# Earlier and finer prefetch of the first two experts' weights at the end of the projection stream, with router scratch moved out of the way

A Trainium2 kernel in raw Bass, reviewed for correctness before it was run.

## The reference

~~~python
import jax, jax.numpy as jnp
from jax import lax
import numpy as np
D_MODEL = 2048
BATCH = 1
SEQ = 256
DEPTH = 1
MEM_LEN = 256
MLA_HEADS = 8
MLA_NOPE_DIM = 128
MLA_ROPE_DIM = 64
MLA_QK_DIM = MLA_NOPE_DIM + MLA_ROPE_DIM
MLA_V_DIM = 128
MLA_Q_RANK = 512
MLA_KV_RANK = 256
SB_HEADS = 8
SB_HEAD_DIM = 128
MLA_OUT = MLA_HEADS * MLA_V_DIM
SB_OUT = SB_HEADS * SB_HEAD_DIM
D_MIX = MLA_OUT + SB_OUT
IN_SPLITS = (MLA_Q_RANK,
             MLA_Q_RANK + MLA_KV_RANK,
             MLA_Q_RANK + MLA_KV_RANK + MLA_ROPE_DIM,
             MLA_Q_RANK + MLA_KV_RANK + MLA_ROPE_DIM + SB_OUT,
             MLA_Q_RANK + MLA_KV_RANK + MLA_ROPE_DIM + 2 * SB_OUT)
IN_COLS = MLA_Q_RANK + MLA_KV_RANK + MLA_ROPE_DIM + 3 * SB_OUT
MEM_HEADS = 4
MEM_HEAD_DIM = 128
N_GROUPS = 4
EXPERTS_PER_GROUP = 8
N_EXPERTS = N_GROUPS * EXPERTS_PER_GROUP
TOP_K = 2
D_EXPERT = 512
Q_BLOCK = 128
ROPE_THETA = 10000.0
EPS = 1e-6
kernel_name = "hymba_mla_stickbreaking_hiermoe_block"
def rms_norm(x, g):
    xf = x.astype(jnp.float32)
    y = xf * lax.rsqrt(jnp.mean(xf * xf, axis=-1, keepdims=True) + EPS)
    return (y * g.astype(jnp.float32)).astype(x.dtype)
def rotary_tables(positions):
    inv_freq = ROPE_THETA ** (-jnp.arange(0, MLA_ROPE_DIM, 2, dtype=jnp.float32) / MLA_ROPE_DIM)
    ang = positions.astype(jnp.float32)[..., None] * inv_freq
    return jnp.cos(ang), jnp.sin(ang)
def apply_rope(x, cos, sin):
    x1, x2 = jnp.split(x.astype(jnp.float32), 2, axis=-1)
    return jnp.concatenate([x1 * cos - x2 * sin, x2 * cos + x1 * sin], axis=-1).astype(x.dtype)
def to_blocks(t):
    b, s, h, d = t.shape
    return t.reshape(b, s // Q_BLOCK, Q_BLOCK, h, d).transpose(1, 0, 3, 2, 4)
def from_blocks(o):
    nb, b, h, blk, d = o.shape
    return o.transpose(1, 0, 3, 2, 4).reshape(b, nb * blk, h, d)
def mla_attention(q, k, v):
    s_len = q.shape[1]
    scale = MLA_QK_DIM ** -0.5
    k_pos = jnp.arange(s_len)
    def block(args):
        q_blk, bi = args
        s = jnp.einsum('bhqd,bkhd->bhqk', q_blk, k).astype(jnp.float32) * scale
        q_pos = bi * Q_BLOCK + jnp.arange(Q_BLOCK)
        mask = k_pos[None, :] <= q_pos[:, None]
        p = jax.nn.softmax(jnp.where(mask, s, -jnp.inf), axis=-1).astype(v.dtype)
        return jnp.einsum('bhqk,bkhd->bhqd', p, v)
    o = lax.map(block, (to_blocks(q), jnp.arange(s_len // Q_BLOCK)))
    return from_blocks(o)
def stick_breaking_attention(q, k, v):
    s_len = q.shape[1]
    scale = SB_HEAD_DIM ** -0.5
    k_pos = jnp.arange(s_len)
    def block(args):
        q_blk, bi = args
        z = jnp.einsum('bhqd,bkhd->bhqk', q_blk, k).astype(jnp.float32) * scale
        q_pos = bi * Q_BLOCK + jnp.arange(Q_BLOCK)
        mask = k_pos[None, :] < q_pos[:, None]
        log_beta = jax.nn.log_sigmoid(z)
        log_1m = jnp.where(mask, jax.nn.log_sigmoid(-z), 0.0)
        later = lax.cumsum(log_1m, axis=3, reverse=True) - log_1m
        a = jnp.where(mask, jnp.exp(log_beta + later), 0.0).astype(v.dtype)
        return jnp.einsum('bhqk,bkhd->bhqd', a, v)
    o = lax.map(block, (to_blocks(q), jnp.arange(s_len // Q_BLOCK)))
    return from_blocks(o)
def memory_cross_attention(h, mem_n, w_q, w_kv, w_o):
    b, s, _ = h.shape
    m = mem_n.shape[1]
    q = (h @ w_q).reshape(b, s, MEM_HEADS, MEM_HEAD_DIM)
    kv = (mem_n @ w_kv).reshape(b, m, 2, MEM_HEADS, MEM_HEAD_DIM)
    k, v = kv[:, :, 0], kv[:, :, 1]
    sc = jnp.einsum('bshd,bmhd->bhsm', q, k).astype(jnp.float32) * (MEM_HEAD_DIM ** -0.5)
    p = jax.nn.softmax(sc, axis=-1).astype(v.dtype)
    o = jnp.einsum('bhsm,bmhd->bshd', p, v).reshape(b, s, MEM_HEADS * MEM_HEAD_DIM)
    return o @ w_o
def hierarchical_moe(h, w_group, b_group, w_expert_router, b_expert, w_gate, w_up, w_down):
    b, s, d = h.shape
    t = h.reshape(b * s, d)
    group_prob = jax.nn.softmax((t @ w_group).astype(jnp.float32) + b_group.astype(jnp.float32), axis=-1)
    p_g, g_idx = lax.top_k(group_prob, 1)
    exp_logits = ((t @ w_expert_router).astype(jnp.float32) + b_expert.astype(jnp.float32)
                  ).reshape(-1, N_GROUPS, EXPERTS_PER_GROUP)
    sel_logits = jnp.einsum('tg,tge->te', jax.nn.one_hot(g_idx[:, 0], N_GROUPS, dtype=jnp.float32), exp_logits)
    p_e, e_idx = lax.top_k(jax.nn.softmax(sel_logits, axis=-1), TOP_K)
    p_e = p_e / jnp.sum(p_e, axis=-1, keepdims=True)
    gates = p_g * p_e
    expert_id = g_idx * EXPERTS_PER_GROUP + e_idx
    combine = jnp.einsum('tk,tke->te', gates,
                         jax.nn.one_hot(expert_id, N_EXPERTS, dtype=jnp.float32)).astype(h.dtype)
    a = jnp.einsum('td,edf->tef', t, w_gate)
    u = jnp.einsum('td,edf->tef', t, w_up)
    act = jax.nn.silu(a) * u * combine[:, :, None]
    y = jnp.einsum('tef,efd->td', act, w_down)
    return y.reshape(b, s, d)
def setup_inputs(seed: int = 0) -> dict:
    key = jax.random.key(seed)
    ks = jax.random.split(key, 26)
    f32 = jnp.float32
    L = DEPTH
    def w(k, shape, fan_in):
        return jax.random.normal(k, shape, f32) * (fan_in ** -0.5)
    def gain(k, shape):
        return 1.0 + 0.02 * jax.random.normal(k, shape, f32)
    return {
        "x": jax.random.normal(ks[0], (BATCH, SEQ, D_MODEL), f32),
        "mem": jax.random.normal(ks[1], (BATCH, MEM_LEN, D_MODEL), f32),
        "positions": jnp.broadcast_to(jnp.arange(SEQ, dtype=jnp.int32), (BATCH, SEQ)),
        "norm_mix": gain(ks[2], (L, D_MODEL)),
        "w_in": w(ks[3], (L, D_MODEL, IN_COLS), D_MODEL),
        "norm_q_lat": gain(ks[4], (L, MLA_Q_RANK)),
        "w_q_b": w(ks[5], (L, MLA_Q_RANK, MLA_HEADS * MLA_QK_DIM), MLA_Q_RANK),
        "norm_kv_lat": gain(ks[6], (L, MLA_KV_RANK)),
        "w_kv_b": w(ks[7], (L, MLA_KV_RANK, MLA_HEADS * (MLA_NOPE_DIM + MLA_V_DIM)), MLA_KV_RANK),
        "norm_mla_out": gain(ks[8], (L, MLA_OUT)),
        "norm_sb_out": gain(ks[9], (L, SB_OUT)),
        "w_out": w(ks[10], (L, D_MIX, D_MODEL), D_MIX),
        "norm_mem_x": gain(ks[11], (L, D_MODEL)),
        "norm_mem_src": gain(ks[12], (L, D_MODEL)),
        "w_mem_q": w(ks[13], (L, D_MODEL, MEM_HEADS * MEM_HEAD_DIM), D_MODEL),
        "w_mem_kv": w(ks[14], (L, D_MODEL, 2 * MEM_HEADS * MEM_HEAD_DIM), D_MODEL),
        "w_mem_o": w(ks[15], (L, MEM_HEADS * MEM_HEAD_DIM, D_MODEL), MEM_HEADS * MEM_HEAD_DIM),
        "norm_ffn": gain(ks[16], (L, D_MODEL)),
        "w_group": w(ks[17], (L, D_MODEL, N_GROUPS), D_MODEL),
        "b_group": 0.01 * jax.random.normal(ks[18], (L, N_GROUPS), f32),
        "w_expert_router": w(ks[19], (L, D_MODEL, N_EXPERTS), D_MODEL),
        "b_expert": 0.01 * jax.random.normal(ks[20], (L, N_EXPERTS), f32),
        "w_gate": w(ks[21], (L, N_EXPERTS, D_MODEL, D_EXPERT), D_MODEL),
        "w_up": w(ks[22], (L, N_EXPERTS, D_MODEL, D_EXPERT), D_MODEL),
        "w_down": w(ks[23], (L, N_EXPERTS, D_EXPERT, D_MODEL), D_EXPERT),
        "norm_final": gain(ks[24], (D_MODEL,)),
    }
def reference(x, mem, positions, norm_mix, w_in, norm_q_lat, w_q_b, norm_kv_lat, w_kv_b,
              norm_mla_out, norm_sb_out, w_out, norm_mem_x, norm_mem_src, w_mem_q, w_mem_kv,
              w_mem_o, norm_ffn, w_group, b_group, w_expert_router, b_expert, w_gate, w_up,
              w_down, norm_final):
    b, s, _ = x.shape
    cos, sin = rotary_tables(positions)
    for l in range(DEPTH):
        h = rms_norm(x, norm_mix[l])
        proj = h @ w_in[l]
        c_q, c_kv, k_pe, q_sb, k_sb, v_sb = jnp.split(proj, IN_SPLITS, axis=-1)
        q = (rms_norm(c_q, norm_q_lat[l]) @ w_q_b[l]).reshape(b, s, MLA_HEADS, MLA_QK_DIM)
        q_nope, q_pe = q[..., :MLA_NOPE_DIM], q[..., MLA_NOPE_DIM:]
        kv = (rms_norm(c_kv, norm_kv_lat[l]) @ w_kv_b[l]).reshape(b, s, MLA_HEADS, MLA_NOPE_DIM + MLA_V_DIM)
        k_nope, v_mla = kv[..., :MLA_NOPE_DIM], kv[..., MLA_NOPE_DIM:]
        q_pe = apply_rope(q_pe, cos[:, :, None, :], sin[:, :, None, :])
        k_pe = apply_rope(k_pe, cos, sin)
        q_mla = jnp.concatenate([q_nope, q_pe], axis=-1)
        k_mla = jnp.concatenate(
            [k_nope, jnp.broadcast_to(k_pe[:, :, None, :], (b, s, MLA_HEADS, MLA_ROPE_DIM))], axis=-1)
        o_mla = mla_attention(q_mla, k_mla, v_mla).reshape(b, s, MLA_OUT)
        o_sb = stick_breaking_attention(q_sb.reshape(b, s, SB_HEADS, SB_HEAD_DIM),
                                        k_sb.reshape(b, s, SB_HEADS, SB_HEAD_DIM),
                                        v_sb.reshape(b, s, SB_HEADS, SB_HEAD_DIM)).reshape(b, s, SB_OUT)
        mixed = jnp.concatenate([rms_norm(o_mla, norm_mla_out[l]), rms_norm(o_sb, norm_sb_out[l])], axis=-1)
        x = x + mixed @ w_out[l]
        mem_n = rms_norm(mem, norm_mem_src[l])
        x = x + memory_cross_attention(rms_norm(x, norm_mem_x[l]), mem_n, w_mem_q[l], w_mem_kv[l], w_mem_o[l])
        x = x + hierarchical_moe(rms_norm(x, norm_ffn[l]), w_group[l], b_group[l], w_expert_router[l],
                                 b_expert[l], w_gate[l], w_up[l], w_down[l])
    return rms_norm(x, norm_final)
_drawn_inputs = setup_inputs
def setup_inputs(seed=0):
    import zlib
    import numpy as np
    out = dict(_drawn_inputs(seed))
    spreads = {}
    factors = {'norm_q_lat': 3.866,
     'norm_kv_lat': 2.902,
     'norm_mla_out': 4.56,
     'norm_sb_out': 3.082,
     'norm_mem_x': 8.0,
     'norm_mem_src': 8.0,
     'norm_ffn': 2.733,
     'b_group': 4.755,
     'b_expert': 4.191,
     'norm_final': 2.841}
    for name, (base, spread) in spreads.items():
        noise = np.random.default_rng([zlib.crc32(name.encode()), seed]).standard_normal(out[name].shape)
        drawn = base * np.exp(spread * noise) if base else spread * noise
        out[name] = __import__('jax').numpy.asarray(drawn.astype(out[name].dtype))
    for name, factor in factors.items():
        out[name] = (out[name] * factor).astype(out[name].dtype)
    return out
~~~

## The kernel before

This version passed the check below.

Parts that the change does not touch are left out, as marked.

~~~python
from contextlib import ExitStack
import concourse.bass as bass
from concourse import mybir
F32 = mybir.dt.float32
F32R = mybir.dt.float32r
I32 = mybir.dt.int32
U32 = mybir.dt.uint32
ALU = mybir.AluOpType
ACT = mybir.ActivationFunctionType
AX = mybir.AxisListType.X
P = 128
SEQ, D = 256, 2048
TT = SEQ // P
KD = D // P
Q_RANK, KV_RANK, ROPE = 512, 256, 64
HEADS, HD = 8, 128
MEM_HEADS = 4
GROUPS, PER_GROUP = 4, 8
EXPERTS = GROUPS * PER_GROUP
FE = 512
SLOTS = 32
NJ = P // SLOTS
MAX_PASSES = SEQ // SLOTS
REFILL = [(0, 2), (2, 4), (4, 8), (8, 16)]
FIRST_GU, SECOND_GU = 16 * 10, 16 * 7
AHEAD = 3
PASS_ROWS = EXPERTS * SLOTS
EPS = 1e-6
SC_MLA = float(HD + ROPE) ** -0.5
SC_SB = float(HD) ** -0.5
BLK = 3 * P
RING = 4
BY_GAIN = 3
LAST_BANKS = [[0, 1, 2, 3], [5, 6, 4, 7]]
X_PARTS = 4
OUT_IN_HEAD = {4: (0,), 5: (1,), 6: (2,), 7: (3, 4)}
MIX_TURNS = [(2,), (3, 4), (5,), (6,), (7,), (), (), ()]
UK = 2
UN = 512
Q_LAT, KV_LAT, SB_Q, SB_K, SB_V, Q_PE, Q_NOPE, K_NOPE, V_MLA = 0, 1, 2, 4, 6, 8, 9, 11, 13
MEM_K, MEM_V, W_OUT, MEM_Q, MEM_O, CHUNKS = 15, 16, 17, 25, 26, 30
def chunk_tiles(c):
    if Q_PE <= c < K_NOPE:
        return Q_RANK // P
    if K_NOPE <= c < MEM_K:
        return KV_RANK // P
    if W_OUT <= c < MEM_Q:
        return HEADS
    return MEM_HEADS if c >= MEM_O else KD
def chunk_cols(c):
    return KV_RANK + ROPE if c == KV_LAT else UN
UNITS = []
for _c in range(CHUNKS):
    if _c == W_OUT:
        UNITS += [(_c + g, i) for i0, i1 in ((0, 3), (3, 4)) for g in range(2) for i in range(i0, i1)]
    elif _c != W_OUT + 1:
        UNITS += [(_c, i) for i in range(chunk_tiles(_c) // UK)]
POS = {unit: n for n, unit in enumerate(UNITS)}
START = [POS[(c, 0)] for c in range(CHUNKS)]
DONE = [POS[(c, chunk_tiles(c) // UK - 1)] + 1 for c in range(CHUNKS)]
EARLY_AT = [START[W_OUT + 2] + 4 + 2 * n for n in range(12)] + [START[MEM_Q] + 5 + n for n in range(4)]
LATENT = [(c, i) for c in range(Q_PE, MEM_K) for i in range(chunk_tiles(c) // UK)]
MEM_UNITS = [(c, i) for c in (MEM_K, MEM_V) for i in range(KD // UK)]
OUT_PAIRS = [0, 1, 4, 2, 5, 6, 3, 7]
TURNED = [SB_Q, SB_Q + 1, SB_K, SB_K + 1, KV_LAT, Q_PE, MEM_K, MEM_Q]
STANDING = [Q_NOPE, Q_NOPE + 1, K_NOPE, K_NOPE + 1]
BY_VECTOR = list(range(W_OUT, MEM_Q)) + list(range(MEM_O, CHUNKS))
SPLITS = [("mix", KD), ("q", 4), ("kv", 2), ("mem", KD), ("memx", KD)]
# ... lines 69 to 73 left out
SPLIT_K = dict(SPLITS)
SPLIT_BANK = []
# ... lines 76 to 81 left out
def layer(nc, x, mem, positions, norm_mix, w_in, norm_q_lat, w_q_b, norm_kv_lat, w_kv_b,
# ... lines 83 to 87 left out
    def S(name):
        if name not in sems:
            sems[name] = ctx.enter_context(nc.semaphore(name))
        return sems[name]
    with ctx:
# ... lines 93 to 159 left out
        mem_junk = place("mem_junk", [P, D], offset=km_at)
        mem_sb = place("mem_sb", [P, TT, D], offset=o_at)
        cq_hi = place("cq_hi", [P, 4, SEQ], F32R, offset=k_at)
        cq_lo = place("cq_lo", [P, 4, SEQ], F32R, offset=k_at + 4096)
        ckv_hi = place("ckv_hi", [P, 2, SEQ], F32R, offset=at[0])
        ckv_lo = place("ckv_lo", [P, 2, SEQ], F32R, offset=at[0] + 2048)
        gu = [place("gu0", [P, 2, KD, FE], offset=e_at),
              place("gu1", [P, 2, KD, FE], offset=w_at)]
        down = place("down", [P, NJ, D], offset=a_hi_at)
        at[0] = max(at[0], e_at + 5 * 16 * 1024)
        a2_hi = place("a2_hi", [P, KD, SEQ], F32R, offset=e_at)
        a2_lo = place("a2_lo", [P, KD, SEQ], F32R, offset=e_at + 16 * 1024)
        at[0] -= (Q_RANK + KV_RANK + ROPE) * TT * 4 - 1024
        p_mla = place("p_mla", [P, 2, BLK])
        pt_mla = place("pt_mla", [P, BLK])
        sb_e = place("sb_e", [P, BLK])
        sb_l = place("sb_l", [P, BLK])
        sb_b = place("sb_b", [P, 2, BLK])
        sb_m = place("sb_m", [P, BLK])
        row_m = place("row_m", [P, HEADS, TT])
        row_n = place("row_n", [P, HEADS, TT])
        row_s = place("row_s", [P, HEADS, TT])
        row_r = place("row_r", [P, HEADS, TT])
        pm = place("pm", [P, 2, 2, SEQ], offset=a_hi_at + 12 * 1024)
        pmt = place("pmt", [P, 2, 2, 2, P], offset=a_hi_at + 4096)
        mrow = place("mrow", [P, 4, MEM_HEADS, TT], offset=a_hi_at + 8192)
        memo_lo = place("memo_lo", [P, MEM_HEADS, SEQ], F32R, offset=w_at + 52 * 1024)
        h_t = place("h_t", [P, 2, 4, SEQ], offset=a_hi_at + 4096)
        end_at = e_at + 80 * 1024
        junk1 = place("junk1", [P, UN], offset=end_at + 6144)
        junk2 = place("junk2", [P, UN], offset=a_hi_at + 12 * 1024)
        w_r = place("w_r", [P, KD, 64], offset=end_at)
        b_r = place("b_r", [P, 36], offset=end_at + 4096)
        rt = place("rt", [P, 800], offset=end_at + 4288)
        top_i = place("top_i", [P, 2, TT, 8], U32, offset=end_at + 7488)
        parts = place("parts", [P, SEQ], offset=a_hi_at + 14 * 1024)
        both = place("both", [P, 36], offset=a_hi_at + 15 * 1024)
        xe = place("xe", [P, KD, SLOTS], offset=end_at)
        xe_raw = place("xe_raw", [P, KD, SLOTS], offset=end_at + 2048)
        y_sb = place("y_sb", [P, UN], offset=end_at + 4096)
        comb_0 = place("comb_0", [P, TT, SLOTS], offset=g_nat_at)
        hot = place("hot", [P, TT, SLOTS], offset=g_nat_at + 256)
        hot_f = place("hot_f", [P, 2, TT, SLOTS], offset=above_at)
        comb_t = place("comb_t", [P, TT, P], offset=mla_mask_at)
        act_t = place("act_t", [P, P], offset=mla_mask_at + 1024)
        comb = place("comb", [P, TT, NJ, SLOTS], offset=end_at + 6144)
        sg = place("sg", [P, P], offset=end_at + 6144 + 1024)
        act = place("act", [P, P], offset=end_at + 6144 + 1536)
        g_fin = place("g_fin", [P, D], offset=e_at)
        g_row = place("g_row", [1, D // 2], offset=e_at + 8192)
        squares = place("squares", [P, UN], offset=w_at)
        squares_v = place("squares_v", [P, UN], offset=w_at + 2048)
        x_gain = place("x_gain", [P, BY_GAIN, UN], offset=w_at + 4096)
        x_sum = place("x_sum", [P, TT, D], offset=e_at + 64 * 1024)
        down_first = place("down_first", [P, 2, D], offset=e_at + 64 * 1024)
        ps = [ctx.enter_context(nc.psum_tensor(f"ps{i}", [P, 512], F32)) for i in range(8)]
        first_turns = [ps[4][:, 0:SEQ], ps[2][:, 0:SEQ]]
        def unit_src(c, i):
            rows = slice(i * UK * P, (i + 1) * UK * P)
            def cols(w, n0, n=UN):
                return w[0, rows, n0:n0 + n].rearrange("(k p) n -> p k n", p=P)
            def headed(w, width, h0, nh, lo, hi):
                return w[0, rows, h0 * width:(h0 + nh) * width].rearrange(
                    "(k p) (h c) -> p k h c", p=P, c=width)[:, :, :, lo:hi]
            if MEM_K <= c <= MEM_V:
                return [cols(w_mem_kv, (c - MEM_K) * UN)]
            if c < Q_PE:
                n0 = {Q_LAT: 0, KV_LAT: Q_RANK}.get(c, Q_RANK + KV_RANK + ROPE + (c - SB_Q) * UN)
# ... lines 228 to 265 left out
        def turn_free(m):
            if m < bank0[KV_LAT]:
                return m - 3
            return m - 1 if m < bank0[MEM_K] else bank0[MEM_K]
        def standing_dst(c):
            h0 = 4 * (c - (Q_NOPE if c < K_NOPE else K_NOPE))
            return (q_t if c < K_NOPE else k_t)[:, h0:h0 + 4, :]
        def acc_bank(c):
            if c in (MEM_K, MEM_V):
                return 2
            return 2 * ((c - W_OUT) % 2) if c >= W_OUT else 2 * (c % 2)
        def bank_user(c):
            return {MEM_K: V_MLA, MEM_V: MEM_K, W_OUT: V_MLA + 1, W_OUT + 1: MEM_V}.get(c, c - 2)
        SS_MEM, SS_X, SS_Q, SS_KV, SS_A, SS_B, SS_X1, SS_X2, = range(0, 16, 2)
        block = ctx.enter_context(nc.Block())
        @block.sync
        def _(sp):
            def load_small():
# ... lines 284 to 286 left out
                    sp.dma_start(g_nat[r0:r0 + rows, :], gain[0].rearrange("(k p) -> k p", p=P)
                                 ).then_inc(S("gains_loaded"), 16)
                for t in range(TT):
                    sp.dma_start(pos_i[:, t:t + 1], positions[0, t * P:(t + 1) * P].rearrange(
                        "(p a) -> p a", a=1)).then_inc(S("pos_loaded"), 16)
                sp.dma_start(g_ffn[:, :], norm_ffn[0].rearrange("(p k) -> p k", k=KD)).then_inc(
                    S("ffn_gain_loaded"), 16)
            def load_piece(e, m, k0, k1):
                w = (w_gate, w_up)[m][0, e].rearrange("(p k) f -> p (k f)", k=KD)
                sp.dma_start(gu[e % 2][:, m, k0:k1, :].rearrange("p k f -> p (k f)"),
                             w[:, k0 * FE:k1 * FE]).then_inc(S(f"gu_loaded{e % 2}"), 16)
            def early_piece(n):
                if n == 0:
                    sp.wait_ge(S("split_turned"), SPLIT0["memx"] // 2)
                    sp.wait_ge(S("out_lo"), KD)
                    sp.wait_ge(S("sums_made"), 1)
                if n < 8:
                    load_piece(0, 1, 2 * n, 2 * n + 2)
                else:
                    j, side = divmod(n - 8, 2)
                    if j == 2 and side == 0:
                        sp.wait_ge(S("w_used"), START[MEM_Q])
                    cols = slice(side * D // 2, (side + 1) * D // 2)
                    sp.dma_start((down_first if j < 2 else down)[:, j, cols],
                                 w_down[0, 0].rearrange("(p j) d -> p j d", j=NJ)[:, j, cols]).then_inc(
                                     S("first_down_loaded"), 16)
            def x_part(n):
                cols = slice(n * D // X_PARTS, (n + 1) * D // X_PARTS)
                sp.dma_start(x_res[:, :, cols], x[0, :, cols].rearrange("(t p) d -> p t d", p=P)
                             ).then_inc(S(f"x_loaded{n}"), 16)
            for u, (c, i) in enumerate(UNITS):
                if u == 0:
                    x_part(0)
                if u == RING:
                    load_small()
                if u >= RING:
                    sp.wait_ge(S("w_split"), u - RING + 1)
                dst = w_raw[:, u % RING, :, 0:chunk_cols(c)]
                (src,) = unit_src(c, i)
                if len(src.shape) == 4:
                    for k in range(UK):
                        sp.dma_start(dst[:, k, :].rearrange("p (h c) -> p h c", h=src.shape[2]),
                                     src[:, k]).then_inc(S(f"w_loaded{u % RING}"), 16)
                else:
                    sp.dma_start(dst, src).then_inc(S(f"w_loaded{u % RING}"), 16)
                if 0 < u < X_PARTS:
                    x_part(u)
                if u in EARLY_AT:
                    early_piece(EARLY_AT.index(u))
            def load_gate_up(e, side, used, sides=(0, 1)):
                sp.wait_ge(S("gu_used1"), used)
                for m in sides:
                    w = (w_gate, w_up)[m][0, e].rearrange("(p k) f -> p (k f)", k=KD)
                    sp.dma_start(gu[side][:, m].rearrange("p k f -> p (k f)"), w).then_inc(
                        S(f"gu_loaded{side}"), 16)
            def load_down(e, used, half=None):
                wd = w_down[0, e].rearrange("(p j) d -> p (j d)", j=NJ)
                cols = slice(0, NJ * D) if half is None else slice(half * 2 * D, (half + 1) * 2 * D)
                if used is not None:
                    sp.wait_ge(S("down_used"), used)
                sp.dma_start(down[:, :, :].rearrange("p j d -> p (j d)")[:, cols], wd[:, cols]).then_inc(
                    S("down_loaded"), 16)
            sp.wait_ge(S("w_used"), START[MEM_O])
            load_piece(0, 0, KD // 2, KD)
            sp.wait_ge(S("mem_scored"), 4)
            load_piece(0, 0, 0, KD // 2)
            sp.wait_ge(S("mem_o"), 4)
            load_piece(1, 1, 12, 16)
            sp.wait_ge(S("w_split"), len(UNITS))
            load_piece(1, 0, 0, 8)
            sp.wait_ge(S("w_used"), len(UNITS) - 2)
            load_piece(1, 0, 12, 16)
            load_piece(1, 1, 4, 8)
            sp.wait_ge(S("w_used"), len(UNITS))
            load_piece(1, 0, 8, 12)
            load_piece(1, 1, 0, 4)
            load_piece(1, 1, 8, 12)
            sp.wait_ge(S("rstd"), 7)
            sp.wait_ge(S("logits_summed"), 1)
            load_down(1, None, half=0)
            for n, (k0, k1) in enumerate(REFILL):
                if k1 < KD // 2:
                    sp.wait_ge(S("first_used"), n + 1)
                else:
                    sp.wait_ge(S(f"gu_used{k1 // KD}"), 1)
                for m in range(2):
                    load_piece(2, m, k0, k1)
            load_down(1, 1, half=1)
            load_gate_up(AHEAD, AHEAD % 2, AHEAD - 1, sides=(0,))
            load_down(AHEAD - 1, AHEAD - 1)
            load_gate_up(AHEAD, AHEAD % 2, AHEAD - 1, sides=(1,))
            load_down(AHEAD, AHEAD)
            with sp.Fori(0, (EXPERTS - AHEAD - 3) // 2) as i:
                for m in range(2):
                    e = 2 * i + AHEAD + 1 + m
                    load_gate_up(e, (AHEAD + 1 + m) % 2, 2 * i + AHEAD + m)
                    load_down(e, 2 * i + AHEAD + 1 + m)
            load_gate_up(EXPERTS - 2, 0, EXPERTS - 3)
            load_down(EXPERTS - 2, EXPERTS - 2)
            sp.wait_ge(S("routed"), 1)
            total = sp.value_load(n_iter[0:1, 0:1], min_val=EXPERTS, max_val=MAX_PASSES * EXPERTS)
            with sp.If(total > EXPERTS):
                with sp.Fori(EXPERTS - 1, total - 1, EXPERTS) as before_:
                    with sp.Fori(0, EXPERTS // 2) as i:
                        odd = (2 * i + EXPERTS - 1) % EXPERTS
                        load_gate_up(odd, 1, before_ + 2 * i - 1)
                        load_down(odd, before_ + 2 * i)
                        load_gate_up(2 * i, 0, before_ + 2 * i)
                        load_down(2 * i, before_ + 2 * i + 1)
            total_1 = sp.value_load(n_iter[0:1, 1:2], min_val=EXPERTS - 1,
                                    max_val=MAX_PASSES * EXPERTS - 1)
# ... lines 398 to 408 left out
            for half in range(2):
                cols = slice(half * D // 2, (half + 1) * D // 2)
                wd = w_down[0, EXPERTS - 1].rearrange("(p j) d -> p j d", j=NJ)
                for j in range(NJ):
                    sp.dma_start(down[:, j, cols], wd[:, j, cols]).then_inc(
                        S(f"last_down{half}{j // 2}"), 16)
            sp.wait_ge(S("gu_used1"), total_1)
# ... lines 416 to 429 left out
        def _(pe):
# ... lines 431 to 444 left out
            def project_units(c, units, a0=0, hi=a_hi, lo=a_lo):
                kn, n = chunk_tiles(c), chunk_cols(c)
                acc = [ps[acc_bank(c) + t] for t in range(TT)]
                for i in units:
# ... lines 449 to 451 left out
                    pe.wait_ge(S("w_rounded"), u + 1)
                    pe.wait_ge(S("w_split"), u + 1)
                    for j in range(UK):
                        k = i * UK + j
                        for t in range(TT):
# ... lines 457 to 461 left out
                            mm = pe.matmul(acc[t][:, 0:n], xl, wh, start=False, stop=(k == kn - 1))
                    mm.then_inc(S("w_used"), 1)
            def project_standing(c, i, hi, lo):
                kn, u, parts = chunk_tiles(c), START[c], DONE[c] - START[c]
                if i == 0:
                    pe.wait_ge(*chunk_out(bank_user(c)))
                    pe.wait_ge(S("w_rounded"), DONE[c])
                    pe.wait_ge(S("w_split"), DONE[c])
                for f in range(4 * i // parts, 4 * (i + 1) // parts):
                    out_f = ps[acc_bank(c) + f // 2][:, f % 2 * SEQ:(f % 2 + 1) * SEQ]
# ... lines 472 to 478 left out
                if i == parts - 1:
                    mm.then_inc(S("w_used"), parts)
            def keep_running(bank, n):
                for _ in range(n):
# ... lines 483 to 485 left out
            def turn(c):
# ... lines 487 to 491 left out
                for b in range(1 if c == KV_LAT else 2):
# ... lines 493 to 496 left out
                    for i in range(1 if c == KV_LAT else 2):
                        for t in range(TT):
                            f = 2 * b + i
                            mm = pe.transpose(bank[:, i * SEQ + t * P:i * SEQ + (t + 1) * P],
                                              nat[:, j % 2, t, f * P:(f + 1) * P], ident[:, :])
                    mm.then_inc(S("turned"), 1)
            pe.wait_ge(S("ident_made"), 1)
            pe.wait_ge(S("mix_gain_loaded"), 16)
# ... lines 505 to 517 left out
            def project_first():
                for k in range(UK):
                    pe.wait_ge(S("split_lo"), k + 1)
                    pe.wait_ge(*((S("first_split"), 1) if k == 0 else (S("w_split"), 1)))
                    for t in range(TT):
                        xh, xl = a_hi[:, k, t * P:(t + 1) * P], a_lo[:, k, t * P:(t + 1) * P]
                        pe.matmul(ps[t][:, :], xh, w_hi[:, 0, k, :], start=(k == 0), stop=False)
                        pe.matmul(ps[t][:, :], xh, w_lo[:, 0, k, :], start=False, stop=False)
                        mm = pe.matmul(ps[t][:, :], xl, w_hi[:, 0, k, :], start=False, stop=False)
                mm.then_inc(S("w_used"), 1)
            for i in range(KD // UK):
                if i == 0:
# ... lines 530 to 540 left out
            for c in range(KV_LAT, Q_PE):
# ... lines 542 to 544 left out
                if c == SB_K + 1:
                    pe.wait_ge(S("turn_copied"), bank0[SB_K])
                    pe.wait_ge(S("latent_scaled"), 2)
                    split_turn("kv", c_kv)
# ... lines 549 to 554 left out
                if c == SB_K:
                    pe.wait_ge(S("turn_copied"), bank0[SB_Q + 1])
                    pe.wait_ge(S("latent_scaled"), 1)
                    split_turn("q", c_q)
            turn(KV_LAT)
            pe.wait_ge(S("turn_copied"), bank0[KV_LAT])
            pe.wait_ge(S("mem_loaded"), 16)
            for n, (c, i) in enumerate(LATENT):
# ... lines 563 to 623 left out
            project_units(MEM_K, [0])
            pe.wait_ge(S("turn_copied"), bank0[MEM_K])
            scores(0)
            pe.wait_ge(S("split_lo"), SPLIT0["mem"] + KD)
# ... lines 628 to 661 left out
            for q in range(1, D // UN):
                project(W_OUT + 2 * q)
                pe.wait_ge(*chunk_out(W_OUT + 2 * q - 1))
                pe.wait_ge(S("turn_copied"), bank0[MEM_K] + 2)
                if q == 1:
                    pe.wait_ge(S("sums_made"), 1)
# ... lines 668 to 674 left out
            def project_tile(c, i, t, hi, lo):
# ... lines 676 to 678 left out
                pe.wait_ge(S("w_rounded"), u + 1)
                pe.wait_ge(S("w_split"), u + 1)
                for j in range(UK):
                    k = i * UK + j
# ... lines 683 to 687 left out
                if t == TT - 1:
                    mm.then_inc(S("w_used"), 1)
                return mm
            def turn_queries(t):
                pe.wait_ge(S(f"queries_copied{t}"), 1)
                for f in range(MEM_HEADS):
                    mm = pe.transpose(ps[5 + t][:, f * P:(f + 1) * P],
                                      nat[:, 1, t, f * P:(f + 1) * P], ident[:, :])
                mm.then_inc(S("turned"), 1)
            def mem_scores(t):
                pe.wait_ge(S("turn_copied"), bank0[MEM_Q] + t + 1)
                for p in range(2):
                    for i in range(2):
                        h = 2 * p + i
                        mm = pe.matmul(ps[2 - 2 * t + p][:, i * SEQ:(i + 1) * SEQ],
                                       qm_t[:, h, t * P:(t + 1) * P], km_t[:, h, :], start=True, stop=True)
                    mm.then_inc(S("mem_scored"), 1)
            def mem_turn(t, p):
                n = 2 * t + p
# ... lines 707 to 714 left out
            def mem_values(t, p):
                pe.wait_ge(S("mem_pt"), 2 * t + p + 1)
                for i in range(2):
                    h = 2 * p + i
                    for m in range(2):
                        mm = pe.matmul(ps[5 + t][:, h * P:(h + 1) * P], v_mem[:, m, h * HD:(h + 1) * HD],
                                       pmt[:, p, i, m, :], start=(m == 0), stop=(m == 1))
                mm.then_inc(S("mem_o"), 1)
            for i in (4, 5):
                project_tile(MEM_Q, i, 0, a2_hi, a2_lo)
# ... lines 725 to 845 left out
            def gate_up(b, side, loads, first=False):
                if b == 0:
                    if first:
                        pe.wait_ge(S("gu_loaded0"), FIRST_GU)
                    elif side == 0:
                        pe.wait_ge(S("gu_loaded0"), 32 * loads + FIRST_GU + 32 * len(REFILL) - 64)
                    else:
                        pe.wait_ge(S("gu_loaded1"), 32 * loads + SECOND_GU - 32)
                for kk in range(KD // 2):
                    k = b * (KD // 2) + kk
                    if first and k == REFILL[1][1]:
                        rank_all()
                    for j in range(NJ):
                        mm = pe.matmul(
                            ps[5][j * SLOTS:(j + 1) * SLOTS, 0:2 * P].rearrange(
# ... lines 861 to 869 left out
            def expert(n, side, loads, m=None):
                for b in range(2):
                    if m is not None:
                        if b == 0:
                            pe.wait_ge(S("y_copied"), n)
                        else:
                            pe.wait_ge(S("y_added"), TT * m + 1)
                        for g in range(NJ):
                            mm = combine(b, g)
                        mm.then_inc(S("combined"), 1)
                    if m is None:
                        pe.wait_ge(*((S("half_ready"), 1) if b == 0 else (S("xe_ready"), 1)))
                    elif b == 0:
                        pe.wait_ge(S("xe_ready"), n + 1)
                        pe.wait_ge(S("act_ready"), n)
                    gate_up(b, side, loads, first=m is None)
                gather(n + 1)
                pe.wait_ge(S("comb_ready"), TT * (n + 1))
                if m is not None:
                    pe.wait_ge(S("bank6_copied"), n)
                for t in range(TT):
                    mm = pe.transpose(ps[6][:, t * P:(t + 1) * P],
                                      comb[:, t].rearrange("p g s -> p (g s)"), ident[:, :])
                mm.then_inc(S("bank6_turned"), 1)
                pe.wait_ge(S("act_turned"), n + 1)
                if m is not None:
                    pe.wait_ge(S("y_copied"), n)
                project_down(n, first=m is None)
                if m is not None:
                    pe.wait_ge(S("y_added"), TT * m + TT)
            def project_down(n, first=False):
                if first:
                    pe.wait_ge(S("first_down_loaded"), 16 * 2 * NJ)
                else:
                    pe.wait_ge(S("down_loaded"), 16 * (n + 1))
                for j in range(NJ):
                    w = down_first if first and j < 2 else down
                    for g in range(NJ):
                        mm = pe.matmul(ps[7][g * SLOTS:(g + 1) * SLOTS, :],
                                       act_t[:, j * SLOTS:(j + 1) * SLOTS],
                                       w[:, j, g * UN:(g + 1) * UN],
                                       start=(j == 0), stop=(j == NJ - 1))
                mm.then_inc(S("down_used"), 1)
            def last_expert(n, m):
                def residual(t, g):
                    pe.matmul(ps[LAST_BANKS[t][g]][:, :], ident[:, :], x_sum[:, t, g * UN:(g + 1) * UN],
                              start=True, stop=False)
                def gate_up_part(part, k0, k1):
                    pe.wait_ge(S(f"last_loaded{part}"), 32)
                    for k in range(k0, k1):
                        for j in range(NJ):
                            mm = pe.matmul(
                                ps[5][j * SLOTS:(j + 1) * SLOTS, 0:2 * P].rearrange(
                                    "s (m f) -> s m f", m=2),
                                xe[:, k, :], gu[1][:, :, k, j * P:(j + 1) * P],
                                start=(k == 0), stop=(k == KD - 1))
                    return mm
                def down_half(half, bank):
                    for jj in range(2):
                        pe.wait_ge(S(f"last_down{half}{jj}"), 32)
                        for q in range(2):
                            for b in range(2):
                                rows = slice((2 * q + b) * SLOTS, (2 * q + b + 1) * SLOTS)
                                j, n0 = 2 * jj + b, (2 * half + q) * UN
                                mm = pe.matmul(ps[bank][rows, :], act_t[:, j * SLOTS:(j + 1) * SLOTS],
                                               down[:, j, n0:n0 + UN], start=(jj == 0), stop=(jj == 1))
                    mm.then_inc(S("last_down_made"), 1)
                def combine_half(half, t):
# ... lines 938 to 947 left out
                def combine_tile(t):
                    for g in range(NJ):
                        mm = combine(t, g)
                    mm.then_inc(S("combined"), 1)
# ... lines 952 to 994 left out
        def _(sc):
            done = [0]
            def rounded(upto):
                for u in range(done[0], min(upto, len(UNITS))):
# ... lines 999 to 1003 left out
                    if u >= RING:
                        sc.wait_ge(S("w_used"), u - RING + 1)
                    sc.activation(w_hi[:, u % RING, :, 0:n], w_raw[:, u % RING, :, 0:n],
                                  ACT.Copy).then_inc(S("w_rounded"), 1)
# ... lines 1008 to 1016 left out
            def split_head(name, g0, used=0, a0=0, hi=a_hi, k_from=0, k_to=None):
                k0, kn = SPLIT0[name], SPLIT_K[name]
                if used:
                    sc.wait_ge(S("w_used"), used)
                for k in range(k_from, kn if k_to is None else k_to):
                    b = (k0 + k) // 2
# ... lines 1023 to 1027 left out
            def out_head(n):
                p = OUT_PAIRS[n]
                sc.wait_ge(S("w_used"), POS[(MEM_V, p)] + 1)
                sc.wait_ge(S("o_copied"), 2 * (p % 4) + 2)
                for i in range(2):
# ... lines 1033 to 1035 left out
            def chunk_copy(c, dst, col=None):
                sc.wait_ge(S("w_used"), DONE[c])
                for t in range(TT):
                    ins = sc.activation(dst(t), ps[acc_bank(c) + t][:, 0:chunk_cols(c)], ACT.Copy,
                                        scale=1.0 if col is None else rstd[:, col + t:col + t + 1])
                ins.then_inc(S("chunk_copied"), 1)
            def to_nat(c, col):
                j = TURNED.index(c)
                if j >= 2:
                    sc.wait_ge(S("turned"), bank0[TURNED[j - 1]])
                chunk_copy(c, lambda t: nat[:, j % 2, t, :], col)
            def x_squares(q, chunk_junk, tiles=range(TT)):
# ... lines 1048 to 1110 left out
            for n, (c, i) in enumerate(LATENT):
# ... lines 1112 to 1118 left out
                elif c in STANDING:
                    sc.wait_ge(S("w_used"), DONE[c])
                    for b in range(2):
                        ins = sc.activation(standing_dst(c)[:, 2 * b:2 * b + 2, :].rearrange("p h t -> p (h t)"),
# ... lines 1123 to 1212 left out
            def mem_pt(t, p):
                n = 2 * t + p
                sc.wait_ge(S("mem_pturned"), n + 1)
                if n >= 2:
                    sc.wait_ge(S("mem_o"), n - 1)
                sc.activation(pmt[:, p].rearrange("q i m t -> q (i m t)"), ps[4 + 3 * p][:, :],
                              ACT.Copy).then_inc(S("mem_pt"), 1)
            def memo_high(t):
                sc.wait_ge(S("mem_o"), 2 * t + 2)
                sc.activation(a_hi[:, 0:MEM_HEADS, t * P:(t + 1) * P],
                              ps[5 + t][:, :].rearrange("p (h t) -> p h t", h=MEM_HEADS),
# ... lines 1224 to 1250 left out
            for t in range(TT):
                sc.wait_ge(S("logits"), 4 + t)
                sc.activation(parts[:, t * P:(t + 1) * P], ps[6 + t][:, 0:P], ACT.Copy).then_inc(
                    S("logits_copied"), 1)
            sc.wait_ge(S("logits_ready"), 1)
# ... lines 1256 to 1319 left out
        def _(ve):
# ... lines 1321 to 1352 left out
            def copy_turned(c):
                dst = None if c == KV_LAT else turned_dst(c)
                for b in range(1 if c == KV_LAT else 2):
                    m = bank0[c] + b
                    ve.wait_ge(S("turned"), m + 1)
                    if c == KV_LAT:
                        ve.wait_ge(S("kpe_cleared"), 1)
# ... lines 1360 to 1385 left out
            for k in range(UK):
# ... lines 1387 to 1392 left out
                ve.tensor_tensor(w_lo[:, 0, k, :], w_raw[:, 0, k, :], w_hi[:, 0, k, :],
                                 ALU.subtract).then_inc(S("first_split" if k == 0 else "w_split"), 1)
            done[0] = 1
            for kk in range(1, KD // 2):
# ... lines 1397 to 1426 left out
            for c in range(Q_LAT, Q_PE):
# ... lines 1428 to 1430 left out
                if SB_Q <= c - 1 < SB_V:
# ... lines 1432 to 1434 left out
                    if c - 1 == SB_K + 1:
                        j = TURNED.index(KV_LAT)
                        ve.wait_ge(S("rope_ready"), 1)
                        ve.wait_ge(S("turned"), bank0[SB_K + 1])
                        ve.wait_ge(*chunk_out(KV_LAT))
                        kn = nat[:, j % 2]
# ... lines 1441 to 1446 left out
            for n, (c, i) in enumerate(LATENT):
# ... lines 1448 to 1457 left out
                if (c, i) == (Q_NOPE + 1, 0):
                    copy_turned(Q_PE)
            ve.wait_ge(S("w_used"), START[MEM_K])
            for i in range(HEADS + 1):
                if i >= 1:
# ... lines 1463 to 1518 left out
            def add_chunk(c, n0):
                ve.wait_ge(S("w_used"), DONE[c])
                for t in range(TT):
                    xs = x_res[:, t, n0:n0 + UN]
                    ins = ve.tensor_tensor(xs, ps[acc_bank(c) + t][:, :], xs, ALU.add)
                ins.then_inc(S("chunk_added"), 1)
            def add_heads(c):
                q, g = divmod(c - W_OUT, 2)
                col = (SS_A, SS_B)[g]
                ve.wait_ge(S("w_used"), DONE[c])
                for t in range(TT):
                    xs = x_res[:, t, q * UN:(q + 1) * UN]
# ... lines 1531 to 1560 left out
            def queries_turned(t):
                m = bank0[MEM_Q] + t
                ve.wait_ge(S("turned"), m + 1)
                ve.tensor_copy(qm_t[:, 0:MEM_HEADS, t * P:(t + 1) * P],
                               ps[5 + t][:, :].rearrange("p (h t) -> p h t", h=MEM_HEADS)).then_inc(
                                   S("turn_copied"), 1)
            def mem_max(t, p):
                ve.wait_ge(S("mem_scored"), 2 * t + p + 1)
                heads = slice(2 * p, 2 * p + 2)
                link(ve.tensor_reduce(mrow[:, 0, heads, t:t + 1],
# ... lines 1571 to 1592 left out
            mem_scale(0, 1)
            ve.wait_ge(S("w_used"), START[MEM_O])
            ve.tensor_scalar(nat[:, 1, 1, :], ps[acc_bank(MEM_Q) + 1][:, :],
                             rstd[:, SS_X1 + 1:SS_X1 + 2], None, ALU.mult).then_inc(
# ... lines 1597 to 1622 left out
            for q in range(2):
                if q == 0:
                    split_w(DONE[MEM_O] + RING - 1)
                ve.wait_ge(S("w_used"), DONE[MEM_O + q])
                add_tile(MEM_O + q, 1).then_inc(S("chunk_added"), 1)
                if q == 0:
# ... lines 1629 to 1633 left out
            def last_copy(t):
                ve.wait_ge(S("last_turned"), t + 1)
                ve.wait_ge(S("logits"), 2)
                ve.tensor_tensor(h_t[:, 1, :, t * P:(t + 1) * P],
                                 ps[4 + t][:, :].rearrange("p (i t) -> p i t", i=4),
                                 g_t[:, 82:86].rearrange("p (i a) -> p i a", a=1).to_broadcast([P, 4, P]),
                                 ALU.mult).then_inc(S("last_copied"), 1)
            ve.tensor_tensor(both[:, :], ident[:, 0:36], ident[:, 64:100], ALU.add).then_inc(
                S("both_made"), 1)
            router_copy(2)
            ve.wait_ge(S("tile_made"), 3)
            add_tile(MEM_O + 3, 0).then_inc(S("tile_added"), 1)
            last_copy(0)
            ve.wait_ge(S("w_used"), DONE[MEM_O + 3])
            add_tile(MEM_O + 3, 1).then_inc(S("chunk_added"), 1)
            last_copy(1)
# ... lines 1650 to 1896 left out
        def _(gp):
# ... lines 1898 to 1968 left out
            norms([SS_X1], D, "sums_made", 2)
            gp.wait_ge(S("turned"), bank0[MEM_Q] + 2)
            gp.memset(w_r[:, :, 36:64], 0.0).then_inc(S("router_consts"), 1)
            gp.dma_start(w_r[:, :, EXPERTS:36], w_group[0].rearrange("(k p) g -> p k g", p=P)).then_inc(
# ... lines 1973 to 2000 left out
_INS = ["x", "mem", "positions", "norm_mix", "w_in", "norm_q_lat", "w_q_b", "norm_kv_lat", "w_kv_b",
# ... lines 2002 to 2004 left out
def kernel(**inputs):
# ... lines 2006 to 2011 left out
    for name in _INS:
        a = _np.ascontiguousarray(inputs[name])
        arrays[f"in_{name}"] = a
        args.append(nc.dram_tensor(f"in_{name}", a.shape, _mybir.dt.from_np(a.dtype),
                                   kind="ExternalInput").ap())
    args.append(nc.dram_tensor("out_0", (1, SEQ, D), F32, kind="ExternalOutput").ap())
# ... lines 2018 to 2021 left out
~~~

## The change

The change starts the MoE weight loads sooner. Pieces of expert 0's gate matrix, expert 1's up matrix, and expert 1's down matrix are issued between the last four projection units, each as soon as the memory beneath it falls free. Expert 1's pieces over `w_raw`, `w_hi` and `w_lo` are cut to match one or two ring slots. `junk2`, `parts` and `both` move off the top of the `a_hi` area so that part of `down` can be filled early, and the semaphore targets on the tensor engine are raised for the new number of transfers.

~~~diff
--- before.py
+++ after.py
@@ -21,9 +21,9 @@
 SLOTS = 32
 NJ = P // SLOTS
 MAX_PASSES = SEQ // SLOTS
 REFILL = [(0, 2), (2, 4), (4, 8), (8, 16)]
-FIRST_GU, SECOND_GU = 16 * 10, 16 * 7
+FIRST_GU, SECOND_GU = 16 * 11, 16 * 11
 AHEAD = 3
 PASS_ROWS = EXPERTS * SLOTS
 EPS = 1e-6
 SC_MLA = float(HD + ROPE) ** -0.5
@@ -186,15 +186,15 @@
         memo_lo = place("memo_lo", [P, MEM_HEADS, SEQ], F32R, offset=w_at + 52 * 1024)
         h_t = place("h_t", [P, 2, 4, SEQ], offset=a_hi_at + 4096)
         end_at = e_at + 80 * 1024
         junk1 = place("junk1", [P, UN], offset=end_at + 6144)
-        junk2 = place("junk2", [P, UN], offset=a_hi_at + 12 * 1024)
+        junk2 = place("junk2", [P, UN], offset=sb_mask_at + 512)
         w_r = place("w_r", [P, KD, 64], offset=end_at)
         b_r = place("b_r", [P, 36], offset=end_at + 4096)
         rt = place("rt", [P, 800], offset=end_at + 4288)
         top_i = place("top_i", [P, 2, TT, 8], U32, offset=end_at + 7488)
-        parts = place("parts", [P, SEQ], offset=a_hi_at + 14 * 1024)
-        both = place("both", [P, 36], offset=a_hi_at + 15 * 1024)
+        parts = place("parts", [P, SEQ], offset=mla_mask_at + 1024)
+        both = place("both", [P, 36], offset=end_at + 7616)
         xe = place("xe", [P, KD, SLOTS], offset=end_at)
         xe_raw = place("xe_raw", [P, KD, SLOTS], offset=end_at + 2048)
         y_sb = place("y_sb", [P, UN], offset=end_at + 4096)
         comb_0 = place("comb_0", [P, TT, SLOTS], offset=g_nat_at)
@@ -313,13 +313,32 @@
             def x_part(n):
                 cols = slice(n * D // X_PARTS, (n + 1) * D // X_PARTS)
                 sp.dma_start(x_res[:, :, cols], x[0, :, cols].rearrange("(t p) d -> p t d", p=P)
                              ).then_inc(S(f"x_loaded{n}"), 16)
+            def load_down_part(e, e0, e1):
+                wd = w_down[0, e].rearrange("(p j) d -> p (j d)", j=NJ)
+                sp.dma_start(down[:, :, :].rearrange("p j d -> p (j d)")[:, e0:e1], wd[:, e0:e1]).then_inc(
+                    S("down_loaded"), 16)
+            last_units = len(UNITS) - RING
             for u, (c, i) in enumerate(UNITS):
                 if u == 0:
                     x_part(0)
                 if u == RING:
                     load_small()
+                if u == last_units:
+                    sp.wait_ge(S("turned"), bank0[MEM_K] + 2)
+                    load_piece(1, 1, 8, 10)
+                if u == last_units + 1:
+                    sp.wait_ge(S("w_used"), START[MEM_O])
+                    load_piece(0, 0, KD // 2, KD)
+                    load_piece(0, 0, 2, KD // 2)
+                if u == last_units + 3:
+                    sp.wait_ge(S("mem_scored"), 4)
+                    load_piece(0, 0, 0, 2)
+                    load_piece(1, 1, 12, 14)
+                    sp.wait_ge(S("mem_o"), 4)
+                    load_piece(1, 1, 14, 16)
+                    load_down_part(1, 3 * D // 2, 2 * D)
                 if u >= RING:
                     sp.wait_ge(S("w_split"), u - RING + 1)
                 dst = w_raw[:, u % RING, :, 0:chunk_cols(c)]
                 (src,) = unit_src(c, i)
@@ -345,26 +364,25 @@
                 if used is not None:
                     sp.wait_ge(S("down_used"), used)
                 sp.dma_start(down[:, :, :].rearrange("p j d -> p (j d)")[:, cols], wd[:, cols]).then_inc(
                     S("down_loaded"), 16)
-            sp.wait_ge(S("w_used"), START[MEM_O])
-            load_piece(0, 0, KD // 2, KD)
-            sp.wait_ge(S("mem_scored"), 4)
-            load_piece(0, 0, 0, KD // 2)
-            sp.wait_ge(S("mem_o"), 4)
-            load_piece(1, 1, 12, 16)
+            sp.wait_ge(S("w_split"), len(UNITS) - 2)
+            load_piece(1, 0, 4, 8)
+            sp.wait_ge(S("w_used"), len(UNITS) - 3)
+            load_piece(1, 0, 12, 14)
+            load_piece(1, 1, 4, 6)
             sp.wait_ge(S("w_split"), len(UNITS))
-            load_piece(1, 0, 0, 8)
+            load_piece(1, 0, 0, 4)
             sp.wait_ge(S("w_used"), len(UNITS) - 2)
-            load_piece(1, 0, 12, 16)
-            load_piece(1, 1, 4, 8)
+            load_piece(1, 0, 14, 16)
+            load_piece(1, 1, 6, 8)
             sp.wait_ge(S("w_used"), len(UNITS))
             load_piece(1, 0, 8, 12)
             load_piece(1, 1, 0, 4)
-            load_piece(1, 1, 8, 12)
+            load_piece(1, 1, 10, 12)
             sp.wait_ge(S("rstd"), 7)
             sp.wait_ge(S("logits_summed"), 1)
-            load_down(1, None, half=0)
+            load_down_part(1, 0, 3 * D // 2)
             for n, (k0, k1) in enumerate(REFILL):
                 if k1 < KD // 2:
                     sp.wait_ge(S("first_used"), n + 1)
                 else:
@@ -900,9 +918,9 @@
             def project_down(n, first=False):
                 if first:
                     pe.wait_ge(S("first_down_loaded"), 16 * 2 * NJ)
                 else:
-                    pe.wait_ge(S("down_loaded"), 16 * (n + 1))
+                    pe.wait_ge(S("down_loaded"), 16 * (n + 2))
                 for j in range(NJ):
                     w = down_first if first and j < 2 else down
                     for g in range(NJ):
                         mm = pe.matmul(ps[7][g * SLOTS:(g + 1) * SLOTS, :],
~~~

## The check

The check is the build for the chip, then a run in the instruction-level simulator with its race detector on. The run must end, and the outputs must be finite and agree with the reference within bounds. The ways it can end:

A. it passes
B. a data race: two accesses to the same memory (SBUF, PSUM or DRAM) that nothing orders, a PSUM bank conflict among them
C. a semaphore race: a wait that different increments can meet, or an increment or clear that is not ordered with a wait and can change what the wait sees
D. deadlock or hang: instructions wait on each other for ever, whether the build finds the cycle, the simulator stops, or the run times out
E. NaN or inf turns up in an output or on the way
F. wrong values: finite, but they differ from the reference by more than the check allows
G. a read of memory that was never written or still holds another tile's data, or an access out of bounds
H. the build refuses the kernel: no space, an operand or instruction that the hardware rules do not allow, or a check of the builder such as low-precision accumulation
I. the chip stops the program with an error

## The review, before the run

**Unit numbering.** `UNITS` has 64+6+4+16+32+8+8 = 138 entries, so `last_units` is 134. Units 134 to 137 sit in ring slots 2, 3, 0 and 1. A slot is 4 KiB in each of `w_raw`, `w_hi` and `w_lo`. The addresses below assume these three are packed from `w_at`.

**Overwrites of ring memory by `gu1`.**
- `w_split >= 136` frees raw slots 2 and 3, which are k 4:8 of matrix 0. Safe.
- `w_used >= 135` frees slot 2 of `w_hi` (matrix 0, k 12:14) and of `w_lo` (matrix 1, k 4:6). Safe.
- `w_used >= 136` frees slot 3 (k 14:16 and 6:8). Safe.
- `w_split >= 138` and `w_used >= 138` cover the rest, including `memo_lo` under matrix 1, k 10:12. Safe.
- Matrix 1, k 8:10 waits for `turned` at `bank0[MEM_K] + 2`. This fits a `nat` half whose last reader is the MEM_K transpose. The placement is not shown.

**Deadlock.** Unit 137 is held behind `mem_o >= 4`. Splitting it also needs ring reuse after unit 133 is used. That use needs tile 1 of the memory output, which already follows `mem_o` 4. The wait at unit 135 needs only units below 130. No cycle found.

**`down`.** Expert 1 now has three transfers: columns 3D/2:2D, 0:3D/2, and the second half. The wait `16 * (n + 2)` gives 48 at n=1 and 64 at n=2, which is exact. The early part covers `a_hi_at` + 12 to 16 KiB, where `pm` lived. `mem_o >= 4` follows the last transpose of `pm`.

**Moved scratch.** `both` starts at `end_at + 7616`, just past `top_i`. It overlaps `junk1`, `sg` and `act`, whose lifetimes appear disjoint from it. `parts` overlaps `act_t`, which is written only after routing. `junk2` runs 2 KiB from `sb_mask_at + 512`, and what follows that mask is not visible. Some risk remains here.

**`gu_loaded0`.** There are eight early pieces plus (8,16), (2,8) and (0,2), so 11. `FIRST_GU = 16 * 11` is exact.

**`gu_loaded1` deserves the least trust.** Expert 1's pieces are:
- Matrix 0: (4,8), (12,14), (0,4), (14,16), (8,12). That is 5.
- Matrix 1: (8,10), (12,14), (14,16), (4,6), (6,8), (0,4), (10,12). That is 7.

The total is 12 transfers, or 192 increments, but `SECOND_GU` is `16 * 11` = 176. Before the change there were seven pieces and `16 * 7`, which matched.

The wait is `pe.wait_ge(S("gu_loaded1"), 32 * loads + SECOND_GU - 32)`. With loads=1 it asks for 176 while several of the 12 transfers may be in flight. No other wait visible on the tensor engine covers all of them. The Trainium skill's page "DMA: Bandwidth & Descriptors" says completions of one issuer are not FIFO and that increments from several transfers can fill one count. Different sets of increments can therefore meet 176, and one piece may still be landing when the matmuls read `gu[1]`.

The shortfall persists. Expert 3 waits for 208 while its two 16-increment loads bring the total to 224, so one of the two matrices is enough to pass.

The waits are too low, so they cannot hang. In simulated time the data may well have landed, so wrong values are unlikely to be the first sign. The race detector should object to the ambiguous wait itself. The unordered read of `gu[1]` against the transfer's write is the same fault seen one instruction later. The kernel's other partial waits use separate semaphores (`x_loaded{n}`, `last_down{half}{jj}`), which suggests such waits are refused.

Chances: A 4%, B 27%, C 60%, D 2%, E 1%, F 2%, G 2%, H 1%, I 1%.

Forecast: C

## The result

The version failed with a semaphore race.

~~~text
SemaphoreRace: PE (I-3488) waits for semaphore $119 gu_loaded1 >= 176, which can be met by SP (I-474) (incremented it to 64), SP (I-476) (incremented it to 80), SP (I-477) (incremented it to 96), SP (I-479) (incremented it to 112), SP (I-481) (incremented it to 128), SP (I-482) (incremented it to 144), SP (I-484) (incremented it to 160), SP (I-485) (incremented it to 176) and also by SP (I-476) (incremented it to 80), SP (I-477) (incremented it to 96), SP (I-479) (incremented it to 112), SP (I-481) (incremented it to 128), SP (I-482) (incremented it to 144), SP (I-484) (incremented it to 160), SP (I-485) (incremented it to 176), SP (I-486) (incremented it to 192): on hardware the wait may pass after either.
~~~

## The repair

A later version passed the same check. Against the failing version:

~~~diff
--- before.py
+++ after.py
@@ -16,19 +16,19 @@
 HEADS, HD = 8, 128
 MEM_HEADS = 4
 GROUPS, PER_GROUP = 4, 8
 EXPERTS = GROUPS * PER_GROUP
 FE = 512
 SLOTS = 32
 NJ = P // SLOTS
 MAX_PASSES = SEQ // SLOTS
 REFILL = [(0, 2), (2, 4), (4, 8), (8, 16)]
-FIRST_GU, SECOND_GU = 16 * 11, 16 * 11
+FIRST_GU, SECOND_GU = 16 * 11, 16 * 12
 AHEAD = 3
 PASS_ROWS = EXPERTS * SLOTS
 EPS = 1e-6
 SC_MLA = float(HD + ROPE) ** -0.5
 SC_SB = float(HD) ** -0.5
 BLK = 3 * P
 RING = 4
 BY_GAIN = 3
 LAST_BANKS = [[0, 1, 2, 3], [5, 6, 4, 7]]
~~~

## Why

The fault is a count that the change left one transfer short. The change sets `FIRST_GU, SECOND_GU = 16 * 11, 16 * 11`, while the sync engine now loads expert 1's gate and up matrices in twelve pieces on `gu_loaded1`, each raising it by 16.

In the sync engine's code order the twelve are:

- Inside the unit loop: `load_piece(1, 1, 8, 10)`, `load_piece(1, 1, 12, 14)`, `load_piece(1, 1, 14, 16)`. The count reaches 48.
- After the loop: `load_piece(1, 0, 4, 8)` brings it to 64. `load_piece(1, 0, 12, 14)` and `load_piece(1, 1, 4, 6)` bring it to 96, and `load_piece(1, 0, 0, 4)` to 112.
- `load_piece(1, 0, 14, 16)` and `load_piece(1, 1, 6, 8)` bring it to 144.
- `load_piece(1, 0, 8, 12)`, `load_piece(1, 1, 0, 4)` and `load_piece(1, 1, 10, 12)` bring it to 192.

The tensor engine waits in `gate_up` with `pe.wait_ge(S("gu_loaded1"), 32 * loads + SECOND_GU - 32)`. With `loads` equal to 1 that is 176. Twelve transfers raise the semaphore and eleven completions satisfy the wait, so it does not say which eleven.

The message shows this. Its instruction numbers fit the code after the loop. I-474 is the fourth piece, which takes the count to 64. The gaps at 475, 478, 480 and 483 fall where the four `sp.wait_ge` lines between the pieces stand. I-486 is the last piece, `load_piece(1, 1, 10, 12)`. The tool's first set runs from I-474 to I-485 and reaches 176. Its second set leaves out I-474 and includes I-486, which takes the count to 192. Either set, with the three earlier pieces, makes eleven.

Before the change there were seven pieces and `16 * 7`, so the wait asked for all of them. The change cut the pieces finer. It raised `FIRST_GU` to eleven, which matches the eight early pieces plus three on `gu_loaded0`. `SECOND_GU` was raised to the same eleven.

The repair is one line: `FIRST_GU, SECOND_GU = 16 * 11, 16 * 12`. At `loads` equal to 1 the wait is now 192, the sum of all twelve, and only one set of completions meets it. The same constant corrects the later waits on that side. At `loads` equal to 2 the wait becomes 224, which is 192 plus expert 3's two loads, where the failing version asked for 208.

This is a cure. It makes the matmuls wait for the bytes that they read, and does not merely quiet the checker. Nothing else differs between the failing and the passing version. The moved `junk2`, `parts` and `both`, the new release waits, the `down_loaded` target of `16 * (n + 2)` and the value of `FIRST_GU` therefore played no part in the failure.

The evidence does not settle why the tool leaves the first three pieces out of its sets. It also does not show whether any piece was still landing in simulated time when the wait passed, or whether a data race on `gu[1]` would have been reported next.

## On a chip

Yes, it could do harm: the wait can pass while one piece of `gu[1]` is still landing, and the matmuls could then use stale bytes as weights and give finite wrong values without an error. This rests on the Trainium skill's page "DMA: Bandwidth & Descriptors", which says that completions from one issuer are not FIFO and reports stale reads on trn2 where DMAs in flight shared a semaphore; no chip run of this kernel is shown. Since `gate_up` waits only `if b == 0`, a late `load_piece(1, 1, 10, 12)` would be read in the second half with no further wait on `gu_loaded1`.

## The review in hindsight

The review was right in cause and letter. The deciding step was to list expert 1's pieces one by one, five for matrix 0 and seven for matrix 1, and to set the total beside the constant: "The total is 12 transfers, or 192 increments, but `SECOND_GU` is `16 * 11` = 176." It then put `loads` equal to 1 into the wait and got the 176 that the tool printed.

The choice of C over B also held. The review argued that the wait is too low to hang and that the ambiguous wait comes before the unordered read of `gu[1]`. The tool did report at the wait.

The places that it left open, such as what follows `sb_mask_at + 512` under `junk2`, are unchanged in the repaired version, which passed the check. No real flaw in the argument appears.

## What to carry to other kernels

When a load is cut into more transfers, recount every transfer on its semaphore and compare the sum with each wait, one semaphore at a time. A `wait_ge` target that is too low does not itself hang. With several DMAs in flight on one semaphore and nothing that orders their increments with each other or with the wait, any wait below the full sum can be met by different sets of completions, so it proves nothing about a particular piece. Follow a shared constant into the later waits built from it, since one wrong base shifts them all.
